# A change to a kernel

A Trainium2 kernel in Tile. Each change is traced through the code before it is run; then its result is given, and at the end why.

## The inputs

From the reference program:

~~~python
D_MODEL = 1024
BATCH = 1
SEQ = 1024
DEPTH = 1
DEC_BATCH = 8
DEC_SEQ = 4
PAST_LEN = 8192
PAGE_SIZE = 128
A_HEADS = 8
A_DK = 128
A_DV = D_MODEL // A_HEADS
A_WIDTH_K = A_HEADS * A_DK
A_WIDTH = A_HEADS * A_DV
A_CHUNK = 64
B_HEADS = 16
B_KV_HEADS = 2
B_GROUP = B_HEADS // B_KV_HEADS
B_HD = 64
B_WIDTH = B_HEADS * B_HD
B_KV_WIDTH = B_KV_HEADS * B_HD
WINDOW = 128
REL_BUCKETS = 32
REL_MAX_DIST = 128
PLE_DIM = 256
EPS = 1e-6
IN_SPLITS = (A_WIDTH_K, A_WIDTH_K, A_WIDTH, A_WIDTH, A_WIDTH,
             B_WIDTH, B_KV_WIDTH, B_KV_WIDTH, B_WIDTH, D_MODEL, D_MODEL)
IN_TOTAL = 2 * A_WIDTH_K + 3 * A_WIDTH + 2 * B_WIDTH + 2 * B_KV_WIDTH + 2 * D_MODEL
kernel_name = 'hgrn2_swa_sink_gated_parallel_decoder_step'
_drawn_inputs = setup_inputs
def setup_inputs(seed: int = 0) -> dict:
    key = jax.random.key(seed)
    ks = jax.random.split(key, 20)
    f32 = jnp.float32
    def nrm(k, shape, s):
        return jax.random.normal(k, shape, f32) * s
    return {
        'x_prompt': nrm(ks[0], (BATCH, SEQ, D_MODEL), 1.0),
        'x_sample': nrm(ks[1], (DEC_BATCH, DEC_SEQ, D_MODEL), 1.0),
        'state_hgrn': nrm(ks[2], (DEPTH, DEC_BATCH, A_HEADS, A_DK, A_DV), 0.5),
        'cache_swa_k': nrm(ks[3], (DEPTH, DEC_BATCH, WINDOW, B_KV_HEADS, B_HD), 1.0),
        'cache_swa_v': nrm(ks[4], (DEPTH, DEC_BATCH, WINDOW, B_KV_HEADS, B_HD), 1.0),
        'p_prompt': nrm(ks[5], (DEPTH, BATCH, SEQ, PLE_DIM), 1.0),
        'p_sample': nrm(ks[6], (DEPTH, DEC_BATCH, DEC_SEQ, PLE_DIM), 1.0),
        'norm_pre': 1.0 + nrm(ks[7], (DEPTH, D_MODEL), 0.05),
        'w_in': nrm(ks[8], (DEPTH, D_MODEL, IN_TOTAL), D_MODEL ** -0.5),
        'hgrn_lb': nrm(ks[9], (DEPTH + 1, A_WIDTH_K), 0.5),
        'hgrn_norm': 1.0 + nrm(ks[10], (DEPTH, A_WIDTH), 0.05),
        'attn_sink': nrm(ks[11], (DEPTH, B_HEADS), 0.5),
        'rel_bias': nrm(ks[12], (REL_BUCKETS, B_HEADS), 0.5),
        'w_pa': nrm(ks[13], (DEPTH, A_WIDTH, D_MODEL), A_WIDTH ** -0.5),
        'w_pb': nrm(ks[14], (DEPTH, B_WIDTH, D_MODEL), B_WIDTH ** -0.5),
        'w_o': nrm(ks[15], (DEPTH, D_MODEL, D_MODEL), D_MODEL ** -0.5),
        'norm_post': 1.0 + nrm(ks[16], (DEPTH, D_MODEL), 0.05),
        'w_ple': nrm(ks[17], (DEPTH, PLE_DIM, D_MODEL), PLE_DIM ** -0.5),
        'w_ple_gate': nrm(ks[18], (DEPTH, D_MODEL, D_MODEL), D_MODEL ** -0.5),
    }
def setup_inputs(seed=0):
    import zlib
    import numpy as np
    out = dict(_drawn_inputs(seed))
    spreads = {}
    factors = {'attn_sink': 8.0}
    for name, (base, spread) in spreads.items():
        noise = np.random.default_rng([zlib.crc32(name.encode()), seed]).standard_normal(out[name].shape)
        drawn = base * np.exp(spread * noise) if base else spread * noise
        out[name] = jnp.asarray(drawn.astype(out[name].dtype))
    for name, factor in factors.items():
        out[name] = (out[name] * factor).astype(out[name].dtype)
    return out
~~~

## The kernel

This version passes the check below. Parts that the changes do not touch are left out, as marked.

~~~python
import math
import numpy as np
import concourse.bass as bass
import concourse.tile as tile
from concourse import mybir
from concourse._compat import with_exitstack
from contextlib import ExitStack
F32 = mybir.dt.float32
F32R = mybir.dt.float32r
BF16 = mybir.dt.bfloat16
I32 = mybir.dt.int32
AF = mybir.ActivationFunctionType
ALU = mybir.AluOpType
PSUM = bass.MemoryType.PSUM
DRAM = bass.MemoryType.DRAM
P = 128
D = 1024
KT = 8
NTOK = 1056
NP = 1024
CH = 352
CHUNKS = ((0, 352), (352, 704), (704, 1056))
FIRST_CHUNKS = ((0, 256), (256, 512), (512, 768), (768, 1056))
NH = 8
NC = 8
EPS = 1e-6
NEG = -1.0e30
O_AQ, O_AF, O_AI, O_AOG, O_AZ = 0, 1024, 2048, 3072, 4096
O_BQ, O_BK, O_BV, O_BZ, O_GA, O_GB = 5120, 6144, 6272, 6400, 7424, 8448
C_ID = 0
C_MA = 128
C_MB = 208
C_M16 = 256
C_SEL = 272
C_VM = 336
C_SM = 344
C_W = C_SM + 2 * 160
def _buckets():
    n = np.arange(128)
    nf = np.maximum(n, 1).astype(np.float32)
    large = 16 + (np.log(nf / np.float32(16)) / np.float32(math.log(8.0)) * np.float32(16)).astype(np.int32)
    return np.where(n < 16, n, np.minimum(large, 31))
def _constants():
    c = np.zeros((P, C_W), np.float32)
# ... lines 45 to 70 left out
    for j in range(383):
        r = j - 127
        e[b[r] if 0 <= r < 128 else 32, j] = 1.0
    e4 = np.zeros((P, 160), np.float32)
    for tt in range(4):
# ... lines 76 to 79 left out
        for s in range(32):
            r = tt - s % 4
            if r >= 0:
                e4[tt * 32 + b[r], 128 + s] = 1.0
    return c, e, e4
@with_exitstack
def tile_decoder_step(ctx: ExitStack, tc: tile.TileContext, x_prompt, x_sample, state_hgrn, cache_k, cache_v,
                      p_prompt, p_sample, norm_pre, w_in, hgrn_lb, hgrn_norm, attn_sink, rel_bias, w_pa, w_pb,
                      w_o, norm_post, w_ple, w_ple_gate, cst_d, e_d, e4_d,
                      y_prompt, y_sample, st_prompt, st_sample, ok_prompt, ov_prompt, ok_sample, ov_sample):
    nc = tc.nc
    V, S, G, T, DM = nc.vector, nc.scalar, nc.gpsimd, nc.tensor, nc.sync
    ctx.enter_context(tc.manual_schedule(engines={mybir.EngineType.PE}))
    def opened(name, bufs=1, space=None, side="left"):
        es = ExitStack()
        kw = {"side": side} if space is None else {"space": space}
        return es.enter_context(tc.tile_pool(name=name, bufs=bufs, reuse_waits="tile", **kw)), es
    cp = ctx.enter_context(tc.tile_pool(name="cp", bufs=1))
    wp = ctx.enter_context(tc.tile_pool(name="wp", bufs=2))
    ep = ctx.enter_context(tc.tile_pool(name="ep", bufs=2))
    dp = ctx.enter_context(tc.tile_pool(name="dp", bufs=1, space=DRAM))
    psg = ctx.enter_context(tc.tile_pool(name="psg", bufs=3, space=PSUM))
    oa_d = [dp.tile([P, NTOK], F32, name=f"oa_d{h}") for h in range(NH)]
    ma_d = [dp.tile([P, NTOK], F32, name=f"ma_d{h}") for h in range(KT)]
    gb_d = [dp.tile([P, NTOK], F32, name=f"gb_d{h}") for h in range(KT)]
    rel_d = dp.tile([16, 384], F32, name="rel_d")
    cst = cp.tile([P, C_W], F32, name="cst")
    ident = cst[:, C_ID:C_ID + P]
    vec = cp.tile([P, 40], F32, name="vec")
    lbt = cp.tile([P, 4, NH], F32, name="lbt")
    sink = cp.tile([P, 16], F32, name="sink")
    ones = cp.tile([P, P], F32, name="ones")
    ssq = cp.tile([P, 9], F32, name="ssq")
    g_post, g_hgrn, g_pre = vec[:, 16:24], vec[:, 24:32], vec[:, 32:40]
    def rsqrt(dst_i, src, scale, tag, pool_):
        n = dst_i.shape[-1]
        a = pool_.tile([P, 16], F32, name=f"rs_a_{tag}", tag="rs_a")[:, :n]
        t = pool_.tile([P, 16], F32, name=f"rs_t_{tag}", tag="rs_t")[:, :n]
        V.tensor_scalar(a, src, scale, EPS, op0=ALU.mult, op1=ALU.add)
        V.tensor_scalar(dst_i, a.bitcast(I32), 1, None, op0=ALU.logical_shift_right)
        V.tensor_scalar(dst_i, dst_i, -1.0, float(0x5F3759DF), op0=ALU.mult, op1=ALU.add)
        y = dst_i.bitcast(F32)
        for _ in range(3):
            V.tensor_tensor(t, y, y, op=ALU.mult)
            V.scalar_tensor_tensor(t, t, -0.5, a, op0=ALU.mult, op1=ALU.mult)
            V.scalar_tensor_tensor(y, t, 1.5, y, op0=ALU.add, op1=ALU.mult)
        return y
    queues = [[], []]
    def enqueue(gen, delay=1, q=0):
        queues[q].append([gen, delay])
    def advance(item):
        d = item[1]
        if callable(d):
            if not d():
                return True
        else:
            item[1] = d - 1
            if item[1] > 0:
                return True
        try:
            item[1] = next(item[0]) or 1
        except StopIteration:
            return False
        return True
    def tick():
        for q in queues:
            if q and not advance(q[0]):
                q.pop(0)
    def drain():
        while any(queues):
            tick()
    wn = [0]
    def weights(srcs, kt=KT, low=None):
        i = wn[0]
        wn[0] += 1
        raw = wp.tile([P, NTOK], F32, name=f"raw{i}", tag="raw")
        raw3 = raw[:, :kt * P].rearrange("p (k m) -> p k m", k=kt)
        for dst, src in srcs:
            DM.dma_start(dst(raw3), src)
        wh = wp.tile([P, KT, P], F32R, name=f"wh{i}", tag="wh")
        wl = wp.tile([P, KT, P], F32R, name=f"wl{i}", tag="wl")
        S.copy(wh[:, :kt, :], raw3)
        (low or V).tensor_tensor(wl[:, :kt, :], raw3, wh[:, :kt, :], op=ALU.subtract)
        return wh, wl
    def w_cols(src, col, kt=KT, low=None):
        return weights([(lambda r: r, src[:, col:col + P].rearrange("(k p) m -> p k m", p=P))], kt, low)
    def w_strips(src, base, c):
        out = []
        for j in range(2):
            col = base + (c + 8 * j) * 64
            out.append((lambda r, j=j: r[:, :, 64 * j:64 * j + 64], src[:, col:col + 64].rearrange("(k p) m -> p k m", p=P)))
        return weights(out)
    def w_rows(i):
        return weights([(lambda r, j=j: r[64 * j:64 * j + 64],
                         w_pb[0, 512 * j:512 * j + 512, i * P:(i + 1) * P].rearrange("(k p) m -> p k m", p=64)) for j in range(2)])
    gn = [0]
    def gemm(w, xh, xl, epilogue, kt=KT, chunks=CHUNKS, quantum=8):
        wh, wl = w
        n = 0
        for lo, hi in chunks:
            gn[0] += 1
            ps = psg.tile([P, 512], F32, name=f"g{gn[0]}", tag="g")[:, :hi - lo]
            sl = slice(lo, hi)
            for k in range(kt):
                for m, (a, b) in enumerate(((wh, xh), (wh, xl), (wl, xh))):
                    T.matmul(ps, a[:, k, :], b(k)[:, sl], start=k == 0 and m == 0, stop=k == kt - 1 and m == 2)
                    n += 1
                    if n % quantum == 0 and not (k == kt - 1 and m == 2):
                        tick()
            epilogue(lo, sl, ps)
            tick()
    def rows(t):
        return lambda k: t[:, k, :]
    ap_, ap_es = opened("ap")
    uHt = ap_.tile([P, KT, NTOK], F32R, name="uH", tag="AH")
    uLt = ap_.tile([P, KT, NTOK], F32R, name="uL", tag="AL")
    uH, uL = rows(uHt), rows(uLt)
    st, st_es = opened("st")
    sps, sps_es = opened("stps", bufs=5, space=PSUM)
    raws = st.tile([40, P], F32, name="raws", bufs=1)
    rs_i = st.tile([P, 9], I32, name="rs_i", bufs=1)
    xts = []
    def load_x(i):
        r = P if i < 8 else 32
        xt = st.tile([P, D], F32, name=f"xt{i}", tag="xt", bufs=7)
        DM.dma_start(xt[:r], x_prompt[0, i * P:(i + 1) * P, :] if i < 8 else x_sample.rearrange("b t d -> (b t) d"))
        xts.append((xt, r))
    V.memset(ssq, 0.0)
    V.memset(ones, 1.0)
    S.dma_start(cst[:, :P], cst_d[:, :P])
    S.dma_start(raws[32:40], norm_pre.rearrange("l (h p) -> (l h) p", p=P))
    S.activation(ones[:, 0:1], ones[:, 0:1], AF.Square)
    load_x(0)
    load_x(1)
    first_w = [w_cols(w_in[0], O_AF, low=G)]
    G.dma_start(raws[0:16], hgrn_lb.rearrange("l (h p) -> (l h) p", p=P))
    G.dma_start(raws[16:24], norm_post.rearrange("l (h p) -> (l h) p", p=P))
    G.dma_start(raws[24:32], hgrn_norm.rearrange("l (h p) -> (l h) p", p=P))
    load_x(2)
    load_x(3)
    first_w.append(w_cols(w_in[0], O_AQ, low=G))
    for i in range(4, 9):
        load_x(i)
    DM.dma_start(cst[:, P:], cst_d[:, P:])
    DM.dma_start(sink, attn_sink.broadcast_to([P, 16]))
    def squares(i):
        xt, r = xts[i]
        sq = st.tile([P, D], BF16, name=f"sq{i}", tag="sq")
        S.activation(sq[:r], xt[:r], AF.Square, accum_out=ssq[:r, i:i + 1])
    def scales(i, n):
        y = rsqrt(rs_i[:, i:i + n], ssq[:, i:i + n], 1.0 / D, f"u{i}", st)
        for j in range(n):
            xt, r = xts[i + j]
            (V if i < 2 else G).tensor_scalar(xt[:r], xt[:r], y[:r, j:j + 1], None, op0=ALU.mult)
    def turn(p, q):
        pt = sps.tile([P, 2, 256], F32, name=f"xp{p}_{q}", tag="xp")
        for k in range(2):
            for j in range(2):
                T.transpose(pt[:, k, j * P:(j + 1) * P], xts[2 * p + j][0][:, (2 * q + k) * P:(2 * q + k + 1) * P], ident)
        dst = slice(256 * p, 256 * p + 256)
        for k in range(2):
            g = g_pre[:, 2 * q + k:2 * q + k + 1]
            S.activation(uHt[:, 2 * q + k, dst], pt[:, k, :], AF.Copy, scale=g)
            V.scalar_tensor_tensor(uLt[:, 2 * q + k, dst], pt[:, k, :], g, uHt[:, 2 * q + k, dst], op0=ALU.mult, op1=ALU.subtract)
    def turn_last():
        pt = sps.tile([P, 8, 32], F32, name="xp8", tag="xp")
        for k in range(KT):
            T.transpose(pt[:, k, :], xts[8][0][:32, k * P:(k + 1) * P], ident[:32, :32])
        ut = st.tile([P, 8, 32], F32, name="ut8", bufs=1)
        dst = slice(NP, NTOK)
        V.tensor_tensor(ut, pt, g_pre[:, :, None].broadcast_to([P, 8, 32]), op=ALU.mult)
        S.copy(uHt[:, :, dst], ut)
        V.tensor_tensor(uLt[:, :, dst], ut, uHt[:, :, dst], op=ALU.subtract)
    def x_rest():
        for p in range(1, 4):
            n = 2 if p < 3 else 3
            for i in range(2 * p, 2 * p + n):
                squares(i)
            scales(2 * p, n)
            for q in range(4):
                yield 1
                turn(p, q)
        turn_last()
    for i in range(2):
        squares(i)
        scales(i, 1)
    pv = sps.tile([P, 512], F32, name="pv", tag="xp")
    T.transpose(pv[:, :40], raws, ident[:40, :40])
    V.tensor_copy(vec, pv[:, :40])
    for q in range(4):
        turn(0, q)
    m = st.tile([P, NH], F32, name="lbm", bufs=1)
    V.tensor_tensor(m, vec[:, 0:8], vec[:, 8:16], op=ALU.max)
    for r in range(2):
        V.tensor_tensor(lbt[:, r, :], vec[:, 8 * r:8 * r + 8], m, op=ALU.subtract)
    S.activation(lbt[:, 0:2, :], lbt[:, 0:2, :], AF.Exp)
    V.tensor_tensor(lbt[:, 2, :], lbt[:, 0, :], lbt[:, 1, :], op=ALU.add)
    V.reciprocal(lbt[:, 2, :], lbt[:, 2, :])
    V.tensor_tensor(lbt[:, 2, :], lbt[:, 2, :], lbt[:, 0, :], op=ALU.mult)
    V.tensor_scalar(lbt[:, 3, :], lbt[:, 2, :], -1.0, 1.0, op0=ALU.mult, op1=ALU.add)
    lb, lb1 = lbt[:, 2, :], lbt[:, 3, :]
    hg = hps = None
    att = None
    ssl = slice(NP, NTOK)
    done = set()
    def until(*keys):
        return lambda: all(k in done for k in keys)
    pn = [0]
    def single(pool_=None, tag="s"):
        pn[0] += 1
        return (pool_ or hps).tile([P, 512], F32, name=f"b{pn[0]}", tag=tag, bufs=1)
    def double():
        pn[0] += 1
        return hps.tile([P, 1024], F32, name=f"d{pn[0]}", tag="d", bufs=2)
    def to_natural(src, dst, copy):
        b = double()
        for i in range(8):
            T.transpose(b[:, i * P:(i + 1) * P], src[:, i * P:(i + 1) * P], ident)
        copy(dst[:, 0:8, :], b.rearrange("p (i v) -> p i v", i=8))
        b = single()
        T.transpose(b[:32, :P], src[:, ssl], ident)
        return b
    def hgrn_proj(h, preloaded=()):
        c0 = h * P
        pre = list(preloaded)
        F = hg.tile([P, NTOK], F32, name=f"F{h}", tag="F")
        K = hg.tile([P, NTOK], F32, name=f"K{h}", tag="K")
        QP = hg.tile([P, 264, 10], F32, name=f"QP{h}", tag="QP")
        F4 = F.rearrange("p (b t) -> p b t", t=4)
        def ep_f(ci, sl, ps):
            S.activation(F[:, sl], ps, AF.Sigmoid)
            V.tensor_scalar(F[:, sl], F[:, sl], lb1[:, h:h + 1], lb[:, h:h + 1], op0=ALU.mult, op1=ALU.add)
            V.tensor_scalar(K[:, sl], F[:, sl], -1.0, 1.0, op0=ALU.mult, op1=ALU.add)
        def ep_q(ci, sl, ps):
            n = ps.shape[-1]
            sq = hg.tile([P, 512], F32, name=f"sq{h}_{ci}", tag="sz", bufs=2)[:, :n]
            S.activation(sq, ps, AF.Sigmoid)
            s4, p4 = (a.rearrange("p (b t) -> p b t", t=4) for a in (sq, ps))
            o = QP[:, ci // 4:(ci + n) // 4, :]
            V.tensor_tensor(o[:, :, 0:3], p4[:, :, 1:4], s4[:, :, 1:4], op=ALU.mult)
            V.tensor_tensor(o[:, :, 6:7], p4[:, :, 0:1], s4[:, :, 0:1], op=ALU.mult)
        if pre:
            wf, wq = pre
            for ch in FIRST_CHUNKS:
                gemm(wf, uH, uL, ep_f, chunks=(ch,))
                gemm(wq, uH, uL, ep_q, chunks=(ch,))
        else:
            gemm(w_cols(w_in[0], O_AF + c0), uH, uL, ep_f)
            gemm(w_cols(w_in[0], O_AQ + c0), uH, uL, ep_q)
        V.tensor_tensor(QP[:, :, 7:8], QP[:, :, 0:1], F4[:, :, 1:2], op=ALU.mult)
        V.tensor_tensor(QP[:, :, 3:5], QP[:, :, 1:3], F4[:, :, 2:4], op=ALU.mult)
        V.tensor_tensor(QP[:, :, 8:9], QP[:, :, 3:4], F4[:, :, 1:2], op=ALU.mult)
        V.tensor_tensor(QP[:, :, 5:6], QP[:, :, 4:5], F4[:, :, 2:3], op=ALU.mult)
        V.tensor_tensor(QP[:, :, 9:10], QP[:, :, 5:6], F4[:, :, 1:2], op=ALU.mult)
        vn = hg.tile([P, 9, P], F32, name=f"vn{h}", tag="vn")
        Gt = hg.tile([P, NTOK], F32, name=f"G{h}", tag="G")
        enqueue(hgrn_chain(h, F4, QP, K, vn, Gt), 2)
        vT = hg.tile([P, 2640], F32, name=f"vT{h}", tag="QP")[:, :NTOK]
        def ep_v(ci, sl, ps):
            S.copy(vT[:, sl], ps)
        def turn_v():
            b = to_natural(vT, vn, S.copy)
            S.copy(vn[:32, 8, :], b[:32, :P])
            done.add(("v", h))
            yield 1
        def ep_og(ci, sl, ps):
            S.activation(Gt[:, sl], ps, AF.Sigmoid)
        def ep_z(ci, sl, ps):
            sz = hg.tile([P, 512], F32, name=f"sz{h}_{ci}", tag="sz", bufs=2)[:, :CH]
            S.activation(sz, ps, AF.Sigmoid)
            V.scalar_tensor_tensor(sz, ps, g_hgrn[:, h:h + 1], sz, op0=ALU.mult, op1=ALU.mult)
            G.tensor_tensor(Gt[:, sl], Gt[:, sl], sz, op=ALU.mult)
        yield
        gemm(w_cols(w_in[0], O_AI + c0), uH, uL, ep_v)
        enqueue(turn_v(), 2, q=1)
        gemm(w_cols(w_in[0], O_AOG + c0), uH, uL, ep_og)
        gemm(w_cols(w_in[0], O_AZ + c0), uH, uL, ep_z)
        done.add(("z", h))
    def halves(ap, hh):
        v = ap.rearrange("p (b two h) -> p b two h", two=2, h=hh)
        return v[:, :, 0, :], v[:, :, 1, :]
    def hgrn_chain(h, F4, QP, K, vn, Gt):
        QE = hg.tile([P, NTOK], F32, name=f"QE{h}", tag="QE")
        RB = hg.tile([P, 64, 24], F32, name=f"RB{h}", tag="RB")
        Tb = hg.tile([P, 1056], F32, name=f"Tb{h}", tag="Tb")
        attD = hg.tile([P, NC, 32], F32, name=f"attD{h}", tag="attD")
        attS = hg.tile([32, 32], F32, name=f"attS{h}", tag="attS")
        S0 = hg.tile([P, 8, P], F32, name=f"S0{h}", tag="S0")
# ... lines 368 to 380 left out
        V.tensor_tensor(R3[:, :, 5, :], R3[:, :, 4, :], T44[:, :, 1:2].broadcast_to([P, 64, 4]), op=ALU.mult)
        yield 3
        bA = double()
        bB = double()
        for c in range(NC):
            for a in range(4):
                s0 = c * P + 32 * a
                T.matmul(bA[32 * a:32 * a + 32, P * c:P * c + 80], K[:, s0:s0 + 32], QP[:, s0 // 4:s0 // 4 + 8, :].rearrange("p b j -> p (b j)"),
                         start=True, stop=True, tile_position=(0, 32 * a))
        T.matmul(bB[:32, 384:464], K[:, ssl], QP[:, 256:264, :].rearrange("p b j -> p (b j)"), start=True, stop=True, tile_position=(0, 0))
        mA = cst[:, C_MA:C_MA + 80].rearrange("p (b j) -> p b j", j=10)
        bA4 = bA.rearrange("p (c x) -> p c x", c=NC)[:, :, 0:80].rearrange("p c (b j) -> p c b j", j=10)
# ... lines 393 to 397 left out
        for n, (lo, hi, t0) in enumerate(((6, 10, 0), (0, 3, 1), (3, 5, 2), (5, 6, 3))):
            mk = mA[:, :, lo:hi]
            if n == 0:
                V.tensor_tensor(aD4, bA4[:, :, :, lo:hi], mk[:, None].broadcast_to([P, NC, 8, hi - lo]), op=ALU.mult)
                V.tensor_tensor(aS3, bS3[:, :, lo:hi], mk[:32], op=ALU.mult)
            else:
                V.copy_predicated(aD4[:, :, :, t0:], mk.bitcast(I32)[:, None].broadcast_to([P, NC, 8, hi - lo]), bA4[:, :, :, lo:hi])
                V.copy_predicated(aS3[:, :, t0:], mk[:32].bitcast(I32), bS3[:, :, lo:hi])
# ... lines 406 to 408 left out
        V.tensor_tensor(T16, T8[:, :, 0], T8[:, :, 1], op=ALU.mult)
        for j, src in ((1, Q16[:, :, 1, :]), (2, R3[:, :, 3, :]), (3, R3[:, :, 5, :])):
            V.tensor_tensor(Q16[:, :, j, :], src, T44[:, :, 0:1].broadcast_to([P, 64, 4]), op=ALU.mult)
        yield 5
        for c in range(NC):
            for a in range(4):
                s0 = c * P + 32 * a
                T.matmul(bB[32 * a:32 * a + 32, 48 * c:48 * c + 48], K[:, s0:s0 + 32], RB[:, s0 // 16:s0 // 16 + 2, :].rearrange("p b j -> p (b j)"),
                         start=True, stop=True, tile_position=(0, 32 * a))
        K16 = K[:, :NP].rearrange("p (b j t) -> p b j t", j=4, t=4)
        V.tensor_tensor(K16[:, :, 0::2, :], K16[:, :, 0::2, :], T44[:, :, 1::2, None].broadcast_to([P, 64, 2, 4]), op=ALU.mult)
# ... lines 420 to 428 left out
        for hh in (16, 32, 64):
# ... lines 430 to 455 left out
            if hh == 16:
                m16 = cst[:, C_M16:C_M16 + 16].bitcast(I32)[:, None, :].broadcast_to([P, NC, 16])
                V.copy_predicated(attD[:, :, 16:32], m16, bB[:, 512:640].rearrange("p (c t) -> p c t", c=NC))
                for a in range(4):
                    r = slice(32 * a, 32 * a + 32)
                    S.copy(att[r, :, r], attD[r])
            elif hh == 32:
                for a in (0, 2):
                    S.copy(att[32 * a:32 * a + 32, :, 32 * a + 32:32 * a + 64],
                           bB[32 * a:32 * a + 32, 640:896].rearrange("p (c t) -> p c t", c=NC))
            else:
                S.copy(att[:64, :, 64:128], bD[:64].rearrange("p (c t) -> p c t", c=NC))
            yield 2
        TC = cur
        kn = hg.tile([P, 9, P], F32, name=f"kn{h}", tag="kn")
        kS = hg.tile([96, P], F32R, name=f"kS{h}", tag="kS")
        b = to_natural(K, kn, S.copy)
        S.copy(kS[0:32], b[:32, :P])
        V.tensor_tensor(kS[32:64], b[:32, :P], kS[0:32], op=ALU.subtract)
        V.tensor_copy(kS[64:96], b[:32, :P])
        yield 2
        while ("v", h) not in done:
            yield 1
        St = hg.tile([P, NC, P], F32, name=f"St{h}", tag="St")
        b = double()
        for c in range(NC):
            T.matmul(b[:, c * P:(c + 1) * P], kn[:, c, :], vn[:, c, :], start=True, stop=True)
        V.tensor_copy(St[:, 0, :], b[:, :P])
        for c in range(1, NC):
            V.scalar_tensor_tensor(St[:, c, :], St[:, c - 1, :], TC[:, c:c + 1], b[:, c * P:(c + 1) * P], op0=ALU.mult, op1=ALU.add)
        DM.dma_start(st_prompt[0, 0, h], St[:, NC - 1, :])
        vS = hg.tile([96, 8, P], F32R, name=f"vS{h}", tag="vS")
        vh = hg.tile([32, 2, P], F32R, name=f"vh{h}", tag="vh")
        S.copy(vh[:, 0, :], vn[:32, 8, :])
        V.tensor_tensor(vh[:, 1, :], vn[:32, 8, :], vh[:, 0, :], op=ALU.subtract)
        mV = cst[:32, C_VM:C_VM + 8][:, :, None].broadcast_to([32, 8, P])
        for i, part in enumerate((0, 0, 1)):
            G.tensor_tensor(vS[32 * i:32 * i + 32], vh[:, part:part + 1, :].broadcast_to([32, 8, P]), mV, op=ALU.mult)
        oi = hg.tile([P, 2, P], F32, name=f"oi{h}", tag="oi")
        b = single()
        for g in range(2):
            for bl in range(4):
                T.matmul(b[32 * bl:32 * bl + 32, g * P:(g + 1) * P], QE[:, ssl], S0[:, 4 * g + bl, :], start=True, stop=True,
                         tile_position=(0, 32 * bl))
        S.copy(oi, b[:, :256].rearrange("p (g v) -> p g v", g=2))
        yield 3
        ssh = hg.tile([P, 9], F32, name=f"ssh{h}", tag="ssh")
        V.memset(ssh, 1.0)
        junk = hg.tile([P, P], F32, name=f"junk{h}", tag="junk")
        bO = double()
        for c in range(NC):
            o = bO[:, c * P:(c + 1) * P]
            T.matmul(o, att[:, c, :], vn[:, c, :], start=True, stop=c == 0)
            if c > 0:
                T.matmul(o, QE[:, c * P:(c + 1) * P], St[:, c - 1, :], start=False, stop=True)
        for c in range(NC):
            S.activation(junk, bO[:, c * P:(c + 1) * P], AF.Square, accum_out=ssh[:, c:c + 1])
        bs = single()
        T.matmul(bs[:32, :P], attS, vn[:32, 8, :], start=True, stop=False, tile_position=(0, 0))
        for g in range(2):
            T.matmul(bs[:32, :P], cst[:, C_SEL + 32 * g:C_SEL + 32 * g + 32], oi[:, g, :], start=False, stop=g == 1, tile_position=(0, 0))
        S.activation(junk[:32], bs[:32, :P], AF.Square, accum_out=ssh[:32, 8:9])
        ri = hg.tile([P, 9], I32, name=f"ri{h}", tag="ri")
        y = rsqrt(ri, ssh, 1.0 / P, f"h{h}", hg)
        on = hg.tile([P, 9, P], F32, name=f"on{h}", tag="kn")
        for c in range(NC):
            S.activation(on[:, c, :], bO[:, c * P:(c + 1) * P], AF.Copy, scale=y[:, c:c + 1])
        S.activation(on[:32, 8, :], bs[:32, :P], AF.Copy, scale=y[:32, 8:9])
        yield 2
        b = double()
        for g in range(2):
            T.matmul(b[:, 512 * g:512 * g + 512], kS, vS[:, 4 * g:4 * g + 4, :], start=True, stop=True)
        for i in range(8):
            V.scalar_tensor_tensor(S0[:, i, :], S0[:, i, :], T4[:, 256 + i:257 + i], b[:, i * P:(i + 1) * P], op0=ALU.mult, op1=ALU.add)
        DM.dma_start(st_sample[0, :, h].rearrange("b d v -> d b v"), S0)
        yield 4
        while ("z", h) not in done:
            yield 1
        b = double()
        for c in range(NC):
# ... lines 536 to 542 left out
    hg, hg_es = opened("hg", side="right")
    att = hg.tile([P, NC, P], F32, name="att")
    G.memset(att, 0.0)
    for h in range(NH):
        proj = hgrn_proj(h, first_w if h == 0 else ())
        next(proj)
        if h == 0:
            assert len(queues[0]) == 1
            sps_es.close()
            st_es.close()
            hps, hps_es = opened("hps", space=PSUM)
        for _ in proj:
            pass
    kv, kv_es = opened("kv")
    KK = [kv.tile([P, NP], F32R, name=f"KK{j}") for j in range(2)]
    KL = [kv.tile([P, NP], F32R, name=f"KL{j}") for j in range(2)]
    KTs = kv.tile([P, 32], F32, name="KTs")
    vN = kv.tile([P, 9, P], F32, name="vN")
    for j in range(2):
        V.memset(KL[j][64 - 64 * j:128 - 64 * j].bitcast(F32), 0.0)
    kt = ep.tile([P, NTOK], F32, name="kt", tag="ep")
    vt = ep.tile([P, NTOK], F32, name="vt", tag="ep")
    def ep_k(ci, sl, ps):
        n = min(sl.stop, NP) - sl.start
        d = slice(sl.start, sl.start + n)
        S.copy(kt[:, sl], ps)
        for j in range(2):
            r = slice(64 * j, 64 * j + 64)
            o = slice(64 - 64 * j, 128 - 64 * j)
            S.copy(KK[j][r, d], kt[r, d])
            V.tensor_copy(KK[j][o, d], kt[r, d])
            V.tensor_tensor(KL[j][r, d], kt[r, d], KK[j][r, d], op=ALU.subtract)
        if sl.stop == NTOK:
            V.tensor_copy(KTs, kt[:, ssl])
    def ep_bv(ci, sl, ps):
        S.copy(vt[:, sl], ps)
    def turn_kv():
        setup = hg.tile([P, 64 * 24], F32, name="setup", tag="RB")
# ... lines 581 to 583 left out
        DM.dma_start(rb[:32], rel_bias)
        yield 1
        b = single()
        T.transpose(b[:, :P], kt[:, NP - P:NP], ident)
        T.transpose(b[:32, P:2 * P], kt[:, ssl], ident)
        ko = hg.tile([P, 2, P], F32, name="ko", tag="oi")
        S.copy(ko[:, 0, :], b[:, :P])
        S.copy(ko[:32, 1, :], b[:32, P:2 * P])
        DM.dma_start(ok_prompt[0, 0].rearrange("s k d -> s (k d)"), ko[:, 0, :])
        for i in range(8):
            DM.dma_start(ok_sample[0, i, 124:128].rearrange("s k d -> s (k d)"), ko[4 * i:4 * i + 4, 1, :])
        yield 3
        b = single()
        T.matmul(b[:16, :384], rb, e33, start=True, stop=True)
        V.tensor_copy(rel, b[:16, :384])
        DM.dma_start(rel_d, rel)
        yield until("vt")
        b = to_natural(vt, vN, S.copy)
        S.copy(vN[:32, 8, :], b[:32, :P])
        DM.dma_start(ov_prompt[0, 0].rearrange("s k d -> s (k d)"), vN[:, 7, :])
        for i in range(8):
            DM.dma_start(ov_sample[0, i, 124:128].rearrange("s k d -> s (k d)"), vN[4 * i:4 * i + 4, 8, :])
    gemm(w_cols(w_in[0], O_BK), uH, uL, ep_k)
    enqueue(turn_kv(), 2)
    gemm(w_cols(w_in[0], O_BV), uH, uL, ep_bv)
    done.add("vt")
    DM.dma_start(ok_sample[0, :, 0:124].rearrange("b s k d -> b (s k d)"), cache_k[0, :, 4:128].rearrange("b s k d -> b (s k d)"))
    DM.dma_start(ov_sample[0, :, 0:124].rearrange("b s k d -> b (s k d)"), cache_v[0, :, 4:128].rearrange("b s k d -> b (s k d)"))
    drain()
    hps_es.close()
    hg_es.close()
    oap, oap_es = opened("oa", side="right")
    oHs, oLs = [], []
    for h in range(NH):
        t = oap.tile([P, NTOK], F32, name=f"oar{h}", tag="oar", bufs=2)
        oHs.append(oap.tile([P, NTOK], F32R, name=f"oH{h}"))
        oLs.append(oap.tile([P, NTOK], F32R, name=f"oL{h}"))
        DM.dma_start(t, oa_d[h])
        S.copy(oHs[h], t)
        V.tensor_tensor(oLs[h], t, oHs[h], op=ALU.subtract)
    sgs = {}
    def gate_a(i):
        sg = ep.tile([P, NTOK], F32, name=f"sga{i}", tag="ep")
        sgs[i] = sg
        def ep_ga(ci, sl, ps):
            S.activation(sg[:, sl], ps, AF.Sigmoid)
        gemm(w_cols(w_in[0], O_GA + i * P), uH, uL, ep_ga)
    gate_a(0)
    for i in range(KT):
        if i + 1 < KT:
            gate_a(i + 1)
        def ep_pa(ci, sl, ps):
            V.tensor_tensor(sgs[i][:, sl], sgs[i][:, sl], ps, op=ALU.mult)
        gemm(w_cols(w_pa[0], i * P), lambda k: oHs[k], lambda k: oLs[k], ep_pa)
        DM.dma_start(ma_d[i], sgs[i])
    oap_es.close()
    obp, obp_es = opened("ob", side="right")
    o32 = [obp.tile([P, NTOK], F32, name=f"o32_{c}") for c in range(KT)]
    aw, aw_es = opened("aw", side="right")
    aps, aps_es = opened("aps", space=PSUM)
    qS = aw.tile([P, 8, 4, 8], F32, name="qS")
    zS = aw.tile([P, 8, 32], F32, name="zS")
    def attention(c, stk, zt):
        hank = aw.tile([P, 2, 256], F32, name=f"hank{c}", tag="hank")
        for j in range(2):
            src = rel_d[c + 8 * j:c + 8 * j + 1, 0:256]
            DM.dma_start(hank[:, j, :], bass.AP(src.tensor, src.offset, [[1, P], [1, 256]]))
        lgs, mxs = [], []
        def logits(hf, half):
            lg, mx = lgs[hf], mxs[hf]
            for j in range(2):
                b = aps.tile([P, 512], F32, name=f"lp{c}_{hf}_{half}_{j}", tag="lg", bufs=2)
# ... lines 656 to 683 left out
        for hf in range(2):
            lgs.append(aw.tile([P, 2, 4, 256], F32, name=f"lg{c}_{hf}", tag="lg", bufs=2))
            mxs.append(aw.tile([P, 4, 8], F32, name=f"mx{c}_{hf}", tag="mx", bufs=2))
# ... lines 687 to 692 left out
        def turn(hf, kb, qs):
            n = len(qs)
            b = aps.tile([P, 512], F32, name=f"pt{c}_{hf}_{kb}", tag="pt", bufs=2)
            for j in range(2):
                for w, q in enumerate(qs):
                    half = 128 if q == kb else 0
                    T.transpose(b[:, 256 * j + P * w:256 * j + P * w + P], lgs[hf][:, j, q - 4 * hf, half:half + P], ident)
            pT = aw.tile([P, 2, 256], F32, name=f"pT{c}_{hf}_{kb}", tag="pT", bufs=3)
            src = b.rearrange("p (j q) -> p j q", j=2)[:, :, :n * P]
            if kb % 2:
                S.copy(pT[:, :, :n * P], src)
            else:
                V.tensor_copy(pT[:, :, :n * P], src)
            return pT
# ... lines 707 to 709 left out
        for n in range(len(items) + 2):
            if n < len(items):
                pend.append((turn(*items[n]), *items[n]))
            if n >= 2:
                pT, hf, kb, qs = pend.pop(0)
                first, last = n in (2, 6), n in (5, 10)
                if first:
                    po = aps.tile([P, 512], F32, name=f"po{c}_{hf}", tag="po")
# ... lines 718 to 730 left out
    def sample_attention():
        relw = aw.tile([P, 2, P], F32, name="relw", tag="stk0", bufs=2)
        t_ = aw.tile([P, NP], F32, name="sx", tag="stk1", bufs=2)
# ... lines 734 to 744 left out
        cK = aw.tile([P, 2, 8, P], F32, name="cK", tag="lg", bufs=2)
        cVt = aw.tile([P, 2, 8, P], F32, name="cV", tag="lg", bufs=2)
# ... lines 747 to 751 left out
        for g in range(2):
            b = aps.tile([P, 512], F32, name=f"ckp{g}", tag="pt", bufs=2)
# ... lines 754 to 756 left out
        for j in range(2):
            b = aps.tile([P, 512], F32, name=f"rsp{j}", tag="lg", bufs=2)
# ... lines 759 to 762 left out
        for j in range(2):
            r = slice(64 * j, 64 * j + 64)
            b = aps.tile([P, 512], F32, name=f"slp{j}", tag="lg", bufs=2)
# ... lines 766 to 786 left out
        pSc = aw.tile([P, 4, P], F32, name="pSc", tag="pT", bufs=3)
        pSn = aw.tile([P, 4, P], F32, name="pSn", tag="pT", bufs=3)
        b = aps.tile([P, 512], F32, name="psc", tag="pt", bufs=2)
        b2 = aps.tile([P, 512], F32, name="psn", tag="pt", bufs=2)
# ... lines 791 to 796 left out
        po = aps.tile([P, 512], F32, name="spo", tag="po")
# ... lines 798 to 807 left out
    for c in range(KT):
        stk = [aw.tile([P, NP], F32R, name=f"stk{c}_{j}", tag=f"stk{j}", bufs=2) for j in range(2)]
        def ep_bq(ci, sl, ps):
            n = min(sl.stop, NP) - sl.start
            d = slice(sl.start, sl.start + n)
            for j in range(2):
                r = slice(64 * j, 64 * j + 64)
                o = slice(64 - 64 * j, 128 - 64 * j)
                S.activation(stk[j][r, d], ps[r, :n], AF.Copy, scale=0.125)
                V.scalar_tensor_tensor(stk[j][o, d], ps[r, :n], 0.125, stk[j][r, d], op0=ALU.mult, op1=ALU.subtract)
            if sl.stop == NTOK:
                S.activation(qS[:, :, :, c], ps[:, n:].rearrange("p (b t) -> p b t", b=8), AF.Copy, scale=0.125)
        gemm(w_strips(w_in[0], O_BQ, c), uH, uL, ep_bq, quantum=6)
        drain()
        zt = aw.tile([P, NTOK], F32, name=f"zt{c}", tag="zt")
        def ep_bz(ci, sl, ps):
            S.activation(zt[:, sl], ps, AF.Tanh, scale=0.5)
            V.scalar_tensor_tensor(zt[:, sl], zt[:, sl], 1.0, ps, op0=ALU.add, op1=ALU.mult)
            if sl.stop == NTOK:
                V.tensor_copy(zS[:, c, :], zt[:, ssl])
        enqueue(attention(c, stk, zt), 1)
        gemm(w_strips(w_in[0], O_BZ, c), uH, uL, ep_bz, quantum=6)
        done.add(("bz", c))
    def gate_b(i):
        sg = ep.tile([P, NTOK], F32, name=f"sgb{i}", tag="ep")
        def ep_gb(ci, sl, ps):
            S.activation(sg[:, sl], ps, AF.Tanh, scale=0.5)
            V.tensor_scalar(sg[:, sl], sg[:, sl], 0.5, 0.5, op0=ALU.mult, op1=ALU.add)
        gemm(w_cols(w_in[0], O_GB + i * P), uH, uL, ep_gb)
        DM.dma_start(gb_d[i], sg)
# ... lines 838 to 846 left out
    for c in range(KT):
        obH.append(obs.tile([P, NTOK], F32R, name=f"obH{c}"))
        obL.append(obs.tile([P, NTOK], F32R, name=f"obL{c}"))
        S.copy(obH[c], o32[c])
        V.tensor_tensor(obL[c], o32[c], obH[c], op=ALU.subtract)
    for i in range(5, KT):
        gate_b(i)
    mHt = ap_.tile([P, KT, NTOK], F32R, name="mH", tag="AH")
    mLt = ap_.tile([P, KT, NTOK], F32R, name="mL", tag="AL")
    mH, mL = rows(mHt), rows(mLt)
    for i in range(KT):
        gbt = ep.tile([P, NTOK], F32, name=f"gbr{i}", tag="ep")
        mat = ep.tile([P, NTOK], F32, name=f"mar{i}", tag="ep")
        DM.dma_start(gbt, gb_d[i])
        DM.dma_start(mat, ma_d[i])
        def ep_pb(ci, sl, ps):
            V.tensor_tensor(gbt[:, sl], gbt[:, sl], ps, op=ALU.mult)
            V.tensor_tensor(gbt[:, sl], gbt[:, sl], mat[:, sl], op=ALU.add)
            S.copy(mHt[:, i, sl], gbt[:, sl])
            V.tensor_tensor(mLt[:, i, sl], gbt[:, sl], mHt[:, i, sl], op=ALU.subtract)
# ... lines 867 to 869 left out
    yp, _ = opened("yp", side="right")
    ctx.enter_context(_)
    fps, _ = opened("fps", space=PSUM)
    ctx.enter_context(_)
    yT = [yp.tile([P, NTOK], F32, name=f"yT{i}") for i in range(KT)]
    acc = yp.tile([P, NTOK], F32, name="acc")
    pH = yp.tile([P, 2, NTOK], F32R, name="pH")
    pL = yp.tile([P, 2, NTOK], F32R, name="pL")
    def turn_p():
        for i in range(9):
            r = P if i < 8 else 32
            pt = yp.tile([P, 256], F32, name=f"pp{i}", tag="pp", bufs=2)
            DM.dma_start(pt[:r], p_prompt[0, 0, i * P:(i + 1) * P, :] if i < 8 else p_sample[0].rearrange("b t d -> (b t) d"))
            yield 3
            b = fps.tile([P, 512], F32, name=f"ppp{i}", tag="xp", bufs=3)
# ... lines 885 to 891 left out
    for i in range(KT):
        def ep_y(ci, sl, ps):
            S.activation(yT[i][:, sl], ps, AF.Copy, scale=g_post[:, i:i + 1])
            if i == 0:
                S.activation(acc[:, sl], ps, AF.Square)
            else:
                sq = ep.tile([P, NTOK], F32, name=f"ysq{i}_{ci}", tag="ep")
                S.activation(sq[:, :CH], ps, AF.Square)
                V.tensor_tensor(acc[:, sl], acc[:, sl], sq[:, :CH], op=ALU.add)
# ... lines 901 to 903 left out
    xp, _ = opened("x1", side="right")
    ctx.enter_context(_)
    x1H = [xp.tile([P, NTOK], F32R, name=f"x1H{i}") for i in range(KT)]
    x1L = [xp.tile([P, NTOK], F32R, name=f"x1L{i}") for i in range(KT)]
    fp, _ = opened("fp")
    ctx.enter_context(_)
    eT = [fp.tile([P, NTOK], F32, name=f"eT{i}") for i in range(KT)]
    def residual():
        xcs = {}
        def load(i):
            xc = fp.tile([P, 9, P], F32, name=f"xc{i}", tag="xc", bufs=2)
            DM.dma_start(xc[:, 0:8, :], x_prompt[0, :, i * P:(i + 1) * P].rearrange("(n p) c -> p n c", p=P))
            DM.dma_start(xc[:32, 8, :], x_sample.rearrange("b t d -> (b t) d")[:, i * P:(i + 1) * P])
            xcs[i] = xc
        for i in range(2):
            load(i)
        b = fps.tile([P, 512], F32, name="sqp", tag="sm", bufs=2)
# ... lines 921 to 926 left out
        ri = fp.tile([P, 9], I32, name="rip")
# ... lines 928 to 930 left out
        for i in range(9):
            r = P if i < 8 else 32
            dgs.append(fp.tile([P, P], F32, name=f"dg{i}", tag="dg", bufs=5))
# ... lines 934 to 937 left out
            if i >= 4:
                for q in (range(5) if i == 4 else (i,)):
                    if q % 4 == 0:
                        bs.append(fps.tile([P, 512], F32, name=f"rbp{q}", tag="sm", bufs=2))
# ... lines 942 to 948 left out
        for i in range(KT):
# ... lines 950 to 953 left out
            for hf in range(3):
                n, r = (4, P) if hf < 2 else (1, 32)
                b = fps.tile([P, 512], F32, name=f"xtp{i}_{hf}", tag="xp", bufs=3)
# ... lines 957 to 970 left out
        def ep_e(ci, sl, ps):
            S.copy(eT[i][:, sl], ps)
        gemm(w_cols(w_ple[0], i * P, 2), rows(pH), rows(pL), ep_e, kt=2, quantum=6)
    drain()
    def turn_out(i):
        on = fp.tile([P, 9, P], F32, name=f"out{i}", tag="xc", bufs=2)
        for hf in range(3):
            n, r = (4, P) if hf < 2 else (1, 32)
            b = fps.tile([P, 512], F32, name=f"op{i}_{hf}", tag="xp", bufs=3)
# ... lines 980 to 989 left out
    for i in range(KT):
        def ep_o(ci, sl, ps):
            sg = ep.tile([P, NTOK], F32, name=f"sgo{i}_{ci}", tag="ep")
            S.activation(sg[:, :CH], ps, AF.Sigmoid)
            V.tensor_tensor(eT[i][:, sl], eT[i][:, sl], sg[:, :CH], op=ALU.mult)
            V.tensor_tensor(yT[i][:, sl], yT[i][:, sl], eT[i][:, sl], op=ALU.add)
# ... lines 996 to 998 left out
_INS = ["x_prompt", "x_sample", "state_hgrn", "cache_swa_k", "cache_swa_v", "p_prompt", "p_sample", "norm_pre", "w_in", "hgrn_lb",
        "hgrn_norm", "attn_sink", "rel_bias", "w_pa", "w_pb", "w_o", "norm_post", "w_ple", "w_ple_gate"]
_OUTS = [(1, 1024, 1024), (8, 4, 1024), (1, 1, 8, 128, 128), (1, 8, 8, 128, 128), (1, 1, 128, 2, 64), (1, 1, 128, 2, 64),
         (1, 8, 128, 2, 64), (1, 8, 128, 2, 64)]
def kernel(**inputs):
# ... lines 1004 to 1010 left out
    for name, a in named:
        arrays[f"in_{name}_dram"] = a
        args.append(nc.dram_tensor(f"in_{name}_dram", a.shape, mybir.dt.from_np(a.dtype), kind="ExternalInput").ap())
    for i, shape in enumerate(_OUTS):
        args.append(nc.dram_tensor(f"out_{i}_dram", shape, F32, kind="ExternalOutput").ap())
# ... lines 1016 to 1020 left out
~~~

## The check

Each version is built for the chip and then run in the instruction-level simulator with its race detector on. The run must end, and the outputs must be finite and agree with the reference within bounds. A version can fail by a data race, a semaphore race, a deadlock, NaN or inf, wrong values, a read of memory that it has not written, or a refusal by the build. The simulator fills memory that was never written with NaN and refuses most reads of bytes that still belong to an earlier tile. Tile gives a tile its slot at its first write; tiles of one tag take their slots in the order in which the code first writes them, while other ready work may be reordered; a deadlock over slots is found when the kernel is built.

## Change 1, to the kernel above

~~~diff
--- before.py
+++ after.py
@@ -20,6 +20,8 @@
 NP = 1024
 CH = 352
 CHUNKS = ((0, 352), (352, 704), (704, 1056))
+X_WAIT = (3, 1, 1)
+X_WAIT2 = (2, 2)
 FIRST_CHUNKS = ((0, 256), (256, 512), (512, 768), (768, 1056))
 NH = 8
 NC = 8
@@ -111,19 +113,28 @@
     ones = cp.tile([P, P], F32, name="ones")
     ssq = cp.tile([P, 9], F32, name="ssq")
     g_post, g_hgrn, g_pre = vec[:, 16:24], vec[:, 24:32], vec[:, 32:40]
-    def rsqrt(dst_i, src, scale, tag, pool_):
+    def rsqrt_steps(dst_i, src, scale, tag, pool_):
         n = dst_i.shape[-1]
-        a = pool_.tile([P, 16], F32, name=f"rs_a_{tag}", tag="rs_a")[:, :n]
-        t = pool_.tile([P, 16], F32, name=f"rs_t_{tag}", tag="rs_t")[:, :n]
+        a = pool_.tile([P, 16], F32, name=f"rs_a_{tag}", tag="rs_a", bufs=2)[:, :n]
+        t = pool_.tile([P, 16], F32, name=f"rs_t_{tag}", tag="rs_t", bufs=2)[:, :n]
+        y = dst_i.bitcast(F32)
         V.tensor_scalar(a, src, scale, EPS, op0=ALU.mult, op1=ALU.add)
+        yield
         V.tensor_scalar(dst_i, a.bitcast(I32), 1, None, op0=ALU.logical_shift_right)
+        yield
         V.tensor_scalar(dst_i, dst_i, -1.0, float(0x5F3759DF), op0=ALU.mult, op1=ALU.add)
-        y = dst_i.bitcast(F32)
+        yield
         for _ in range(3):
             V.tensor_tensor(t, y, y, op=ALU.mult)
+            yield
             V.scalar_tensor_tensor(t, t, -0.5, a, op0=ALU.mult, op1=ALU.mult)
+            yield
             V.scalar_tensor_tensor(y, t, 1.5, y, op0=ALU.add, op1=ALU.mult)
-        return y
+            yield
+    def rsqrt(dst_i, src, scale, tag, pool_):
+        for _ in rsqrt_steps(dst_i, src, scale, tag, pool_):
+            pass
+        return dst_i.bitcast(F32)
     queues = [[], []]
     def enqueue(gen, delay=1, q=0):
         queues[q].append([gen, delay])
@@ -149,7 +160,7 @@
         while any(queues):
             tick()
     wn = [0]
-    def weights(srcs, kt=KT, low=None):
+    def weights(srcs, kt=KT, split=True):
         i = wn[0]
         wn[0] += 1
         raw = wp.tile([P, NTOK], F32, name=f"raw{i}", tag="raw")
@@ -158,11 +169,13 @@
             DM.dma_start(dst(raw3), src)
         wh = wp.tile([P, KT, P], F32R, name=f"wh{i}", tag="wh")
         wl = wp.tile([P, KT, P], F32R, name=f"wl{i}", tag="wl")
+        if not split:
+            return wh, wl, raw3
         S.copy(wh[:, :kt, :], raw3)
-        (low or V).tensor_tensor(wl[:, :kt, :], raw3, wh[:, :kt, :], op=ALU.subtract)
+        V.tensor_tensor(wl[:, :kt, :], raw3, wh[:, :kt, :], op=ALU.subtract)
         return wh, wl
-    def w_cols(src, col, kt=KT, low=None):
-        return weights([(lambda r: r, src[:, col:col + P].rearrange("(k p) m -> p k m", p=P))], kt, low)
+    def w_cols(src, col, kt=KT, split=True):
+        return weights([(lambda r: r, src[:, col:col + P].rearrange("(k p) m -> p k m", p=P))], kt, split)
     def w_strips(src, base, c):
         out = []
         for j in range(2):
@@ -204,34 +217,42 @@
         xt = st.tile([P, D], F32, name=f"xt{i}", tag="xt", bufs=7)
         DM.dma_start(xt[:r], x_prompt[0, i * P:(i + 1) * P, :] if i < 8 else x_sample.rearrange("b t d -> (b t) d"))
         xts.append((xt, r))
+    first = ExitStack()
+    first.enter_context(tc.manual_schedule(engines={mybir.EngineType.Activation, mybir.EngineType.DVE, mybir.EngineType.Pool}))
+    V.memset(ones, 1.0)
     V.memset(ssq, 0.0)
-    V.memset(ones, 1.0)
     S.dma_start(cst[:, :P], cst_d[:, :P])
+    S.dma_start(raws[0:16], hgrn_lb.rearrange("l (h p) -> (l h) p", p=P))
     S.dma_start(raws[32:40], norm_pre.rearrange("l (h p) -> (l h) p", p=P))
-    S.activation(ones[:, 0:1], ones[:, 0:1], AF.Square)
+    S.dma_start(raws[16:24], norm_post.rearrange("l (h p) -> (l h) p", p=P))
+    S.dma_start(raws[24:32], hgrn_norm.rearrange("l (h p) -> (l h) p", p=P))
+    S.activation(ssq[:, 8:9], ones[:, 0:1], AF.Exp)
     load_x(0)
     load_x(1)
-    first_w = [w_cols(w_in[0], O_AF, low=G)]
-    G.dma_start(raws[0:16], hgrn_lb.rearrange("l (h p) -> (l h) p", p=P))
-    G.dma_start(raws[16:24], norm_post.rearrange("l (h p) -> (l h) p", p=P))
-    G.dma_start(raws[24:32], hgrn_norm.rearrange("l (h p) -> (l h) p", p=P))
-    load_x(2)
-    load_x(3)
-    first_w.append(w_cols(w_in[0], O_AQ, low=G))
-    for i in range(4, 9):
+    first_w = [w_cols(w_in[0], c, split=False) for c in (O_AF, O_AQ)]
+    for i in range(2, 9):
         load_x(i)
     DM.dma_start(cst[:, P:], cst_d[:, P:])
     DM.dma_start(sink, attn_sink.broadcast_to([P, 16]))
+    def split_w(i):
+        wh, wl, raw3 = first_w[i]
+        S.copy(wh, raw3)
+        G.tensor_tensor(wl, raw3, wh, op=ALU.subtract)
     def squares(i):
         xt, r = xts[i]
         sq = st.tile([P, D], BF16, name=f"sq{i}", tag="sq")
         S.activation(sq[:r], xt[:r], AF.Square, accum_out=ssq[:r, i:i + 1])
-    def scales(i, n):
-        y = rsqrt(rs_i[:, i:i + n], ssq[:, i:i + n], 1.0 / D, f"u{i}", st)
-        for j in range(n):
-            xt, r = xts[i + j]
-            (V if i < 2 else G).tensor_scalar(xt[:r], xt[:r], y[:r, j:j + 1], None, op0=ALU.mult)
-    def turn(p, q):
+    def chain(i, n):
+        return rsqrt_steps(rs_i[:, i:i + n], ssq[:, i:i + n], 1.0 / D, f"u{i}", st)
+    def run(gen, n=16):
+        for _ in range(n):
+            if next(gen, 0) == 0:
+                break
+    def scale(i, hf):
+        xt, r = xts[i]
+        c = slice(512 * hf, 512 * hf + 512)
+        V.tensor_scalar(xt[:r, c], xt[:r, c], rs_i.bitcast(F32)[:r, i:i + 1], None, op0=ALU.mult)
+    def turn(p, q, beside=()):
         pt = sps.tile([P, 2, 256], F32, name=f"xp{p}_{q}", tag="xp")
         for k in range(2):
             for j in range(2):
@@ -240,6 +261,8 @@
         for k in range(2):
             g = g_pre[:, 2 * q + k:2 * q + k + 1]
             S.activation(uHt[:, 2 * q + k, dst], pt[:, k, :], AF.Copy, scale=g)
+            if beside:
+                run(beside, 2)
             V.scalar_tensor_tensor(uLt[:, 2 * q + k, dst], pt[:, k, :], g, uHt[:, 2 * q + k, dst], op0=ALU.mult, op1=ALU.subtract)
     def turn_last():
         pt = sps.tile([P, 8, 32], F32, name="xp8", tag="xp")
@@ -251,30 +274,59 @@
         S.copy(uHt[:, :, dst], ut)
         V.tensor_tensor(uLt[:, :, dst], ut, uHt[:, :, dst], op=ALU.subtract)
     def x_rest():
+        squares(2)
+        yield 1
+        squares(3)
+        yield 1
+        nxt = chain(2, 2)
         for p in range(1, 4):
-            n = 2 if p < 3 else 3
-            for i in range(2 * p, 2 * p + n):
-                squares(i)
-            scales(2 * p, n)
+            run(nxt)
+            yield 1
+            if p < 3:
+                n = 2 if p < 2 else 3
+                for i in range(2 * p + 2, 2 * p + 2 + n):
+                    squares(i)
+                    yield 1
+                nxt = chain(2 * p + 2, n)
+            for hf in range(2):
+                for i in range(2 * p, 2 * p + (2 if p < 3 else 3)):
+                    scale(i, hf)
+            yield X_WAIT[p - 1]
             for q in range(4):
+                turn(p, q, nxt if p < 3 else ())
                 yield 1
-                turn(p, q)
+            if p < 3:
+                yield X_WAIT2[p - 1]
         turn_last()
-    for i in range(2):
-        squares(i)
-        scales(i, 1)
+    squares(0)
     pv = sps.tile([P, 512], F32, name="pv", tag="xp")
     T.transpose(pv[:, :40], raws, ident[:40, :40])
     V.tensor_copy(vec, pv[:, :40])
-    for q in range(4):
-        turn(0, q)
     m = st.tile([P, NH], F32, name="lbm", bufs=1)
     V.tensor_tensor(m, vec[:, 0:8], vec[:, 8:16], op=ALU.max)
     for r in range(2):
         V.tensor_tensor(lbt[:, r, :], vec[:, 8 * r:8 * r + 8], m, op=ALU.subtract)
     S.activation(lbt[:, 0:2, :], lbt[:, 0:2, :], AF.Exp)
+    squares(1)
+    S.activation(ssq[:, 8:9], ones[:, 0:1], AF.Sigmoid)
+    ch0, ch1 = chain(0, 1), chain(1, 1)
+    run(ch0, 9)
+    for _ in range(3):
+        run(ch1, 1)
+        run(ch0, 1)
+    run(ch0)
+    split_w(0)
+    split_w(1)
+    scale(0, 0)
+    run(ch1, 3)
+    scale(0, 1)
+    run(ch1)
+    scale(1, 0)
+    scale(1, 1)
     V.tensor_tensor(lbt[:, 2, :], lbt[:, 0, :], lbt[:, 1, :], op=ALU.add)
     V.reciprocal(lbt[:, 2, :], lbt[:, 2, :])
+    for q in range(4):
+        turn(0, q)
     V.tensor_tensor(lbt[:, 2, :], lbt[:, 2, :], lbt[:, 0, :], op=ALU.mult)
     V.tensor_scalar(lbt[:, 3, :], lbt[:, 2, :], -1.0, 1.0, op0=ALU.mult, op1=ALU.add)
     lb, lb1 = lbt[:, 2, :], lbt[:, 3, :]
@@ -321,8 +373,8 @@
         if pre:
             wf, wq = pre
             for ch in FIRST_CHUNKS:
-                gemm(wf, uH, uL, ep_f, chunks=(ch,))
-                gemm(wq, uH, uL, ep_q, chunks=(ch,))
+                gemm(wf[:2], uH, uL, ep_f, chunks=(ch,), quantum=4)
+                gemm(wq[:2], uH, uL, ep_q, chunks=(ch,), quantum=4)
         else:
             gemm(w_cols(w_in[0], O_AF + c0), uH, uL, ep_f)
             gemm(w_cols(w_in[0], O_AQ + c0), uH, uL, ep_q)
@@ -547,6 +599,7 @@
         proj = hgrn_proj(h, first_w if h == 0 else ())
         next(proj)
         if h == 0:
+            first.close()
             assert len(queues[0]) == 1
             sps_es.close()
             st_es.close()
~~~

### Trace

**Step 1. The hunks.**
- Constants `X_WAIT`, `X_WAIT2`: tick delays only.
- `rsqrt` becomes the generator `rsqrt_steps` plus a wrapper; tags `rs_a`, `rs_t` get two slots each.
- `weights`, `w_cols`: `low` is replaced by `split`; unsplit returns a triple with `raw3`.
- Preamble: manual schedule for ACT, DVE and Pool; the `raws` DMAs move to ACT; `ssq[:, 8:9]` becomes the target of two table-warming activations; load order changes.
- `split_w`, `chain`, `run`, `scale` are new; `turn` takes `beside`.
- `x_rest` is rewritten; the opening sequence is interleaved.
- First gemms use `wf[:2]` and `quantum=4`; `first.close()` follows `next(proj)`.

**Step 2. The generator.** One `next` emits one vector op. The count is 1+1+1+3·3 = 12 ops, each followed by a yield of None. In `run`, `next(gen, 0) == 0` is False for None and True on exhaustion, so `run(gen)` with n=16 completes 12. The wrapper exhausts the generator and returns the same bitcast view, so the later callers get what they got.

**Step 3. Interleaving of ch0 and ch1.** `run(ch0, 9)` emits ops 1 to 9. Three rounds emit ch1 ops 1 to 3 and ch0 ops 10 to 12. `scale(0, 0)` comes after ch0 op 12, so column 0 of `rs_i` is final. `run(ch1, 3)` emits 4 to 6, `run(ch1)` 7 to 12, and only then `scale(1, 0)`. Could the two chains share scratch? Both are open at once, and `bufs=2` gives each its own `a` and `t`. Chain(2,2) takes the first slot again, whose readers were all emitted earlier. No overlap of three chains occurs.

**Step 4. The ssq column 8.** Exp writes e there, Sigmoid writes about 0.73, then `squares(8)` writes rows 0 to 31 by `accum_out`. Does `accum_out` add to old contents? The kernel itself answers: `V.memset(ssh, 1.0)` precedes `accum_out=ssh[:, c:c + 1]` and the result is used as the sum, scaled by 1/P, so a residue of 1 would be visible as an error of order 1/128 there. Even if it did add here, 0.73 over 1024 shifts the sample scale by under 0.2 percent. Rows 32 to 127 hold a finite positive number; chain(6,3) computes on them, and `scale(8, hf)` uses only `y[:32]` through `[:r]`. No NaN, and memset precedes both writes in emission order, with Tile ordering the cross-engine WAW.

**Step 5. Weights.** `raw0`, `raw1` are filled by SP DMAs over all 1024 columns. `split_w(0)` and `split_w(1)` write `wh`, `wl` of each before any gemm is emitted. The Pool subtract reads SBUF and writes SBUF, legal as the skill's PSUM rule does not apply. Tag order: wh0, wl0, wh1, wl1 are first written before those of `O_AI`, which is called after `first.close()`. `wf[:2]` unpacks as two in `wh, wl = w`. Other calls keep `split=True`, and no printed caller still passes `low`.

**Step 6. Ticks against reads.** The `enqueue(x_rest())` line is not among the printed lines; it must lie in an omitted range, and delay 1 is taken first. With quantum 4 a 24-matmul gemm ticks at n=4,8,12,16,20 and once after the epilogue: 6, so 12 per chunk.
- Ticks 1, 2: squares(2), squares(3). Tick 3: chain(2,2). Ticks 4, 5: squares(4), (5). Tick 6: scales of 2 and 3, yield 3. Ticks 9 to 12: turn(1,0) to turn(1,3).
- Chunk 1 (256 to 512) starts after tick 12: all four turns are emitted.
- Tick 13 yields 2; tick 15 `run(nxt)`; 16 to 18 squares(6), (7), (8); 19 scales of 4 and 5; 20 to 23 turn(2,0..3).
- Chunk 2 starts after tick 24: ready.
- Tick 24 yields 2; 26 `run(nxt)`; 27 scales of 6, 7, 8; 28 to 31 turn(3,0..3); 32 `turn_last` and exhaustion.
- Chunk 3 starts after tick 36: ready, columns 1024 to 1056 included.

**Step 7. What if the hidden delay is 2?** Then turn(1,3) falls on tick 13, after four matmuls of chunk 1, which reach k=1. Rows k=6,7 are read from matmul 19 on. The write still comes first. Small shifts are thus tolerated.

**Step 8. The assertion.** After tick 32 `x_rest` pops. `hgrn_chain` is enqueued before the bare `yield`, and no tick lies between. `len(queues[0]) == 1` holds.

**Step 9. `beside`.** For p=1, `nxt` is chain(4,2), created after squares(4) and (5). Two turns' halves each run 2 ops: 4 per turn, 16 over four turns, enough for 12. `scale(4, hf)` comes later at tick 19. For p=2 the same holds with chain(6,3) after squares(8). For p=3 the argument is `()`, falsy.

**Step 10. In-order cycles.** With four engines in program order, each wait must point backward in the text or close no cycle.
- PE: `pv` waits for `raws` (all 40 rows: 0:16, 16:24, 24:32, 32:40) and `cst[:, :P]`, both on ACT's DMA queue earlier.
- ACT: Exp on `lbt` waits for DVE subtracts placed earlier, which wait for `pv`. `squares(1)`, Sigmoid and `S.copy(wh, raw3)` wait on SP loads.
- DVE: `lbt` add waits for that Exp, earlier in text.
- SP: xt7 and xt8 need slots of xt0 and xt1, freed by turn(0,*). Those turns need x0, x1, `g_pre` and `ident`, none loaded by SP behind xt7. raw0 and raw1 are requested before xt2, so `split_w` is not behind the blocked loads.
- PSUM: `xp` has five banks: pv plus turn(0,0..3); turn(1,0) reuses pv's, already copied. With psg's three the total is eight.

No cycle shows up.

**Step 11. Epilogues under manual order.** `ep_f`, `ep_q` take `lb1`, `lb` written before. `ps` slots are three, each freed by an earlier-emitted epilogue. `sq` in tag `sz` has two slots, freed by earlier DVE reads. Pool's queue holds two splits and the `att` memset, no cycle.

**Step 12. Space.** `rs_a`, `rs_t` grow by 128 bytes in each pool, 256 where st and hg coexist. Printed tiles there: cp 3556, wp 24832, ep 8448, ap 67584, st 32580, hg 72072: 209072 against about 212,800. Lines 368 to 455 are partly omitted, so the total cannot be formed; growth is small.

**Step 13. Weighing.** No fault was found. The riskiest new access is chunk 1's read of `uHt[:, 6:8, 256:512]`, closed by `turn(p, q, nxt if p < 3 else ())` at tick 12 of 12, with slack inside the gemm. Residual risks are unseen space and the nested manual schedule in the builder. The forecast is a pass.

Verdict before the run: it passes the check (chance of passing: 88 in 100).

### Result

The version passed the check.

## Why change 1 passed

A near version deadlocked:

~~~text
DeadlockException: Deadlock detected!
Tile ssh1_1935 (needed by I-1936, InstMemset from kernel.py::555) is waiting for a slot of tag 'ssh' of pool 'hg' (bufs=1); all of that tag's slots are held by ssh0_1156.
Tile rs_a_u1_177 (needed by I-179, InstTensorScalarPtr from kernel.py::121) is waiting for a slot of tag 'rs_a' of pool 'st' (bufs=1); all of that tag's slots are held by rs_a_u0_166.
Tile xt7_147 (needed by I-148, InstDMACopy from kernel.py::218) is waiting for a slot of tag 'xt' of pool 'st' (bufs=7); all of that tag's slots are held by xt0_125, xt1_127, xt2_137, xt3_139, xt4_141, xt5_143, xt6_145.
[cut]
~~~

From that version to this one:

~~~diff
--- before.py
+++ after.py
@@ -116,6 +116,6 @@
     def rsqrt_steps(dst_i, src, scale, tag, pool_):
         n = dst_i.shape[-1]
-        a = pool_.tile([P, 16], F32, name=f"rs_a_{tag}", tag="rs_a")[:, :n]
-        t = pool_.tile([P, 16], F32, name=f"rs_t_{tag}", tag="rs_t")[:, :n]
+        a = pool_.tile([P, 16], F32, name=f"rs_a_{tag}", tag="rs_a", bufs=2)[:, :n]
+        t = pool_.tile([P, 16], F32, name=f"rs_t_{tag}", tag="rs_t", bufs=2)[:, :n]
         y = dst_i.bitcast(F32)
         V.tensor_scalar(a, src, scale, EPS, op0=ALU.mult, op1=ALU.add)
~~~

The opening runs two Newton chains interleaved on DVE while `first` puts DVE under manual schedule, so DVE issues in the written order. `run(ch0, 9)` emits ops 1 to 9 of `ch0`; the next loop emits `run(ch1, 1)` before `run(ch0, 1)`. Op 1 of `ch1` writes its tile `a`, tag `rs_a`. But op 11 of `ch0`, `V.scalar_tensor_tensor(t, t, -0.5, a, ...)`, still has to read the `a` of `ch0`, and it stands later in the same order.

With one slot, op 1 of `ch1` waits for a release that only an op behind it can give. The near version's message names this pair: `rs_a_u1_177` waits in pool `st` (bufs=1), and the slot is held by `rs_a_u0_166`. Its `xt7` entry is likely a consequence: `turn(0, q)` must read `xt0` and `xt1` first, after scales stuck behind the same op. The `ssh1` entry is likely further fallout.

`bufs=2` on `rs_a` and `rs_t` gives each chain its own scratch. At most two chains are open at once, and `ch0` and `ch1` both end before `chain(2, 2)` starts. The rule, that a tile takes its slot at its first write, is a stated condition of the check; the order is in the code.

On a chip. No chip run of this version is shown, and a pass in the simulator leaves that open.

The trace in hindsight. The forecast was right. Step 3 decided it: "Both are open at once, and `bufs=2` gives each its own `a` and `t`." It asks about shared scratch without saying that a single slot would deadlock, which the near version's message shows. Step 10 is false where it says "`squares(1)`, Sigmoid and `S.copy(wh, raw3)` wait on SP loads": the Sigmoid reads `ones[:, 0:1]`, written by `V.memset`, so its operand is no SP load. Step 11 is false where it says that `ep_q` takes `lb1` and `lb`: only `ep_f` reads them, and `ep_q` reads only `ps` and its own sigmoid. The tick count (12 per chunk, x_rest ended at tick 32) and the space sum of 209072 recount correctly. Steps 6 and 7 assume a delay for the unprinted `enqueue` of `x_rest`; step 12 rests on omitted lines too. The pass settles the space and nested-schedule doubts of step 13 for the build and simulator.

To carry over. When two calls of a helper that allocates tagged scratch are interleaved on an engine in manual order, count the instances open at once against that tag's `bufs`, and find whether the second's first write precedes the first's last read.
